# A change to a kernel

A Trainium2 kernel in raw Bass. Each change is traced through the code before it is run; then its result is given, and at the end why.

## The inputs

From the reference program:

~~~python
D_MODEL = 1024
BATCH = 1
SEQ = 256
DEPTH = 1
N_META = 16
GDN_HEADS = 8
GDN_DK = 128
GDN_DV = 128
CONV_WIDTH = 4
CHUNK = 64
ATT_HEADS = 8
ATT_KV_HEADS = 2
ATT_HD = 128
ATT_GROUP = ATT_HEADS // ATT_KV_HEADS
IDX_HEADS = 8
IDX_HD = 64
TOPK_MAX = 256
Q_BLOCK = 128
ROPE_THETA = 10000.0
D_FF = 4 * D_MODEL
EPS = 1e-6
GDN_QK_W = GDN_HEADS * GDN_DK
GDN_V_W = GDN_HEADS * GDN_DV
ATT_Q_W = ATT_HEADS * ATT_HD
ATT_KV_W = ATT_KV_HEADS * ATT_HD
SPLITS = (GDN_QK_W, GDN_QK_W, GDN_V_W, GDN_V_W, GDN_HEADS, GDN_HEADS,
          ATT_Q_W, ATT_KV_W, ATT_KV_W, IDX_HEADS * IDX_HD, IDX_HD, IDX_HEADS,
          D_MODEL, D_MODEL)
N_IN = sum(SPLITS)
DEPTH_2 = 2
N_A_LAYERS = DEPTH_2 // 2
N_B_LAYERS = DEPTH_2 - N_A_LAYERS
RET_HEADS = 4
RET_QK_DIM = D_MODEL // RET_HEADS
RET_V_DIM = 2 * RET_QK_DIM
RET_CHUNK = 128
DIFF_HEAD_DIM = 64
DIFF_HEADS = D_MODEL // (2 * DIFF_HEAD_DIM)
D_FF_2 = ((8 * D_MODEL // 3 + 127) // 128) * 128
CONV_WIDTH_2 = 3
ROPE_BASE = 10000.0
def setup_inputs(seed=0):
    out = dict(first_inputs(seed))
    for name, value in second_inputs(seed + 1).items():
        if name != "x":
            out[name + "_2"] = value
    return out
def setup_inputs(seed=0):
    import zlib
    import numpy as np
    out = dict(_drawn_inputs(seed))
    spreads = {}
    factors = {'post_mlp_norm': 2.693,
     'a_norm_post_2': 4.49,
     'kv_norm_2': 5.011,
     'b_norm_pre_2': 7.735,
     'b_norm_post_2': 63.671,
     'b_subln_2': 58.531,
     'ffn_norm_pre_2': 2.99,
     'ffn_norm_post_2': 4.402,
     'ffn_conv_b_2': 3.004}
    for name, (base, spread) in spreads.items():
        noise = np.random.default_rng([zlib.crc32(name.encode()), seed]).standard_normal(out[name].shape)
        drawn = base * np.exp(spread * noise) if base else spread * noise
        out[name] = __import__('jax').numpy.asarray(drawn.astype(out[name].dtype))
    for name, factor in factors.items():
        out[name] = (out[name] * factor).astype(out[name].dtype)
    return out
~~~

## The kernel

This version passes the check below. Parts that the changes do not touch are left out, as marked.

~~~python
import math
from contextlib import ExitStack
import numpy as np
import concourse.bass as bass
from concourse import mybir
F32 = mybir.dt.float32
F32R = mybir.dt.float32r
ALU = mybir.AluOpType
ACT = mybir.ActivationFunctionType
AX = mybir.AxisListType
P = 128
D = 1024
KT = D // P
NCOL = 256
META = 16
QLO = META - 4
SEQ = 256
T1 = META + SEQ
# ... lines 19 to 29 left out
STREAM = [("small", 1), ("qkv", 12), ("iq", 2), ("av", 1), ("ak", 1), ("aq", 4), ("gb", 4), ("z", 4),
# ... lines 31 to 42 left out
          ("alog", 8), ("dtb", 8), ("lam", 256)]
PCOL = {}
_at = 0
for _name, _count in PARAMS:
    PCOL[_name] = _at
# ... lines 48 to 55 stand in the diff
for _name, _count in CONST1:
    CCOL[_name] = _at
    _at += _count
NC1 = _at
_at = 0
for _name, _count in CONST2:
    CCOL[_name] = _at
    _at += _count
NC2 = _at
# ... lines 65 to 72 stand in the diff
             ("gate", 1), ("hi", 1), ("lo", 1), ("product", 1), ("squares", 1), ("root", 0), ("finish", 0),
             ("gate", 2), ("turn", 0), ("low", 0), ("hi", 2), ("lo", 2),
             ("gate", 3), ("finish", 1), ("hi", 3), ("lo", 3), ("product", 2), ("squares", 2),
             ("gate", 4), ("turn", 1), ("low", 1), ("hi", 4), ("lo", 4),
             ("gate", 5), ("hi", 5), ("lo", 5), ("product", 3), ("squares", 3), ("root", 2), ("finish", 2),
             ("gate", 6), ("turn", 2), ("low", 2), ("hi", 6), ("lo", 6), ("gate", 7), ("finish", 3), ("hi", 7), ("lo", 7)]
DIFF = [("dv", 0), ("dv", 1), ("dk", 0), ("dq", 0), ("dk", 1), ("dq", 1), ("dk", 2), ("dq", 2), ("dk", 3), ("dq", 3),
        ("dv", 2), ("dv", 3)]
STEP_SLOTS = ("iq", "av", "ak", "aq")
GATE_SLOTS = [(name, j) for name in ("gb", "z", "ga") for j in range(4)]
CHUNKS = [(META, P), (META + P, P), (0, META)]
# ... lines 84 to 86 left out
    def link(self, ins):
        ins.then_inc(self.sem, 1)
        self.n = self.n + 1
        self.eng.wait_ge(self.sem, self.n)
def slots(eng, name, step, body=4, chain=None, links=0, lead=0):
# ... lines 92 to 96 left out
        before = chain.n if chain else 0
# ... lines 98 to 106 left out
def program(nc, stream, params, const1, const2, x_in, x_tok, gains, y_out):
    ctx = ExitStack()
    with ctx:
# ... lines 110 to 112 left out
        def at(name, off, shape, dt=F32):
            return nc.alloc_sbuf_tensor_at(name, shape, dt, offset=base + off)
# ... lines 115 to 130 left out
        bcg = nxt("bcg", [P, 2, 17])
# ... lines 132 to 151 left out
        knorm, kroot, kgain, kgrow = (par[:, spare + 17 * n:spare + 17 * n + 17] for n in range(4))
        kmeta = par[0:META, spare + 68:spare + 76]
# ... lines 154 to 159 left out
        B = HB + 8704
# ... lines 161 to 163 left out
        aq = at("aq", B + 43520, [P, 8, SEQ])
        ak = at("ak", B + 51712, [P, 2, T1])
        av = at("av", B + 53888, [P, 3, NCOL])
        iq = at("iq", B + 56960, [P, 4, SEQ])
        ik = at("ik", B + 61056, [P, T1])
        ctmp = at("ctmp", B + 62144, [P, 2, 2, T1])
        lms = (at("lm", B + 62144, [P, 8, T1]), at("lm_b", HB, [P, 8, T1]))
        ibs = (at("ibias", B + 70848, [P, T1]), at("ibias_b", B + 112640, [P, T1]))
# ... lines 172 to 177 stand in the diff
        shi = at("shi", B + 43520, [P, 8, SEQ], F32R)
        slo = at("slo", B + 51712, [P, 8, SEQ], F32R)
        m1 = at("m1", B + 92672, [P, 8, SEQ])
        yo = at("yo", B + 101376, [P, 8, SEQ])
# ... lines 182 to 191 left out
        DEAD = PC + 4 * CCOL["cosa"]
# ... lines 193 to 266 left out
        AUX = [ctx.enter_context(nc.psum_tensor(f"aux{n}", [P, 512], F32)) for n in range(4)]
        def sem(name):
            return ctx.enter_context(nc.semaphore(name))
# ... lines 270 to 288 left out
        def S(name):
            if name not in named:
                named[name] = sem(name)
            return named[name]
        filled = [0] * 4
        USE = {}
        def use(bank, *names):
            for name in names:
                filled[bank] += 1
                USE[name] = (bank, filled[bank])
        def fill(name):
            bank, n = USE[name]
            if n > 1:
                nc.tensor.wait_ge(aux_free[bank], n - 1)
            return AUX[bank]
        def is_full(ins, name):
            ins.then_inc(aux_full[USE[name][0]], 1)
        def full(eng, name):
            bank, n = USE[name]
            eng.wait_ge(aux_full[bank], n)
            return AUX[bank]
        def is_free(ins, name):
            ins.then_inc(aux_free[USE[name][0]], 1)
# ... lines 312 to 315 left out
        def cst(name, rows=P, t=c1, lo=0, n=None):
            a = CCOL[name] + lo
            width = dict(CONST1 + CONST2)[name] - lo if n is None else n
            return t[0:rows, a:a + width]
        ident = cst("ident")
        use(2, "norm_mix")
        use(3, "small_t")
        turn_at = [0]
        def use_next(*names):
# ... lines 325 to 341 stand in the diff
            for hh in range(H1):
                use(hh % 2, f"tr{t}_{hh}")
                if hh % 4 == 3:
                    use(2 + hh // 4, f"pv{t}_{hh // 4}")
# ... lines 346 to 358 left out
        def use_pair(bank, name):
            for g in range(2):
                use(bank + g, f"{name}_{g}")
        for bank, name in ((0, "vt0_0"), (1, "kt0_0"), (2, "vt1_0"), (3, "kt1_0"), (0, "vt1_1"), (1, "kt1_1"),
                           (2, "gb0_0"), (3, "gb1_0"), (0, "gb1_1"), (1, "kk0_0"), (2, "kk1_0"), (3, "qk1_0"),
                           (0, "kk1_1"), (1, "qk1_1")):
            use(bank, name)
        for k in range(3):
            use(k, f"spread1_{k}")
        use_pair(2, "first_x1")
        use_pair(0, "x1_4")
        use(0, "v0_0")
# ... lines 371 to 376 left out
        for bank, name in ((2, "r1_0"), (0, "gb2_0"), (1, "gb2_1"), (3, "r1_1")):
            use(bank, name)
# ... lines 379 to 403 left out
        for hh in range(4):
            use(hh, f"rs{hh}")
        for hh in range(4):
# ... lines 407 to 444 left out
        def mm3(out, s0, kt, cols, hi, lo, start, stop, swap=False):
# ... lines 446 to 453 left out
        def feature_slot(s0, pair, hi, lo, ready=None, t0=0):
# ... lines 455 to 499 left out
        pair_first = {}
# ... lines 501 to 516 left out
        def pe_layer(name, hi, lo, body=4, lead=0, ready=None, pre=None):
# ... lines 518 to 533 left out
            def step(s0, it, j):
# ... lines 535 to 543 left out
                else:
                    feature_slot(s0, u0 % 2, hi, lo, ready=ready if j == 0 else None,
                                 t0=QLO if name == "qkv" and j < 4 else 0).then_inc(slot_done, 1)
# ... lines 547 to 555 left out
        def pe_post_layer(pe, name, hi, lo, ready, kts, count, behind=None, pre=None):
# ... lines 557 to 590 left out
        def turn(pre, kt, c):
# ... lines 592 to 626 left out
        def bc(a, n):
            return a.unsqueeze(1).to_broadcast([a.shape[0], n, a.shape[1]])
# ... lines 629 to 635 left out
        def pair_done(eng, u):
            eng.wait_ge(pair_free[u % 2], u // 2 + 1)
# ... lines 638 to 678 left out
        def pool_body(pool, own):
            pool.wait_ge(S("rope"), 6)
            pool_low(pool, FIRST["gb"], FIRST["gb"] + 1)
            pool.wait_ge(S("rope"), 9)
# ... lines 683 to 766 left out
        def act_layer_out(act, own, name, pre=None):
# ... lines 768 to 796 left out
        def act_body(act, own):
# ... lines 798 to 813 left out
            def conv(s0, it, j):
# ... lines 815 to 818 left out
                for t in range(2):
                    col = (2 * j + t) * 4 + 3 + it * 32
                    t0 = QLO if j < 4 else 0
# ... lines 822 to 826 left out
                nc.scalar.activation(qkv[:, bass.ds(2 * j + 8 * it, 2), t0:T1], ctmp[:, u0 % 2, :, t0:T1], ACT.Silu)\
# ... lines 828 to 848 left out
        def act_attend(act, own):
# ... lines 850 to 852 left out
            is_free(nc.scalar.copy(small[0:META, 2, :], b[0:META, 64:88]), "small_t")
            def squares(w, dst, t0):
                nc.scalar.activation(dst[:, :, t0:T1], qkv[:, 8 * w:8 * w + 8, t0:T1], ACT.Square).then_inc(S("l2sq"), 1)
            squares(1, sqk, 0)
            def decay():
                after(act, "small_t")
                nc.scalar.activation(bg[:, :, 0:8], small[:, :, 0:8], ACT.Sigmoid)
                nc.scalar.activation(aexp[:], pcol("alog", 0, 8), ACT.Exp)
                act.wait_ge(S("g_arg"), 1)
# ... lines 862 to 867 stand in the diff
                if name == "av":
# ... lines 869 to 877 stand in the diff
                W = META + P + t * P
                for hh in range(4 * half, 4 * half + 4):
                    b = full(act, f"idx{t}_{hh}")
                    n = t * H1 + hh
                    if n >= 4:
                        act.wait_ge(S("relu_used"), n - 3)
                    is_free(nc.scalar.activation(irelu[:, hh % 4, 0:W], b[:, 0:W], ACT.Relu), f"idx{t}_{hh}")
            for step in PROJECT:
                if step[0] == "idx":
                    relus(step[1], step[2])
                    if step[2] == 0:
                        load_hi(FIRST[("av", "ak")[step[1]]] + 3, 0)
                elif step[0] == "avt":
                    act.wait_ge(S("pad"), 1)
                    b = full(act, "avt0")
# ... lines 893 to 905 stand in the diff
                    if step == ("iq", 1):
                        decay()
            gates = {"gb": gbs, "z": zs, "ga": gas}
            def gate_out(n, func=ACT.Copy):
                name, j = GATE_SLOTS[n]
                dst = gates[name]
                s, u = FIRST[name] + j, pair_first[name] + j
                act.wait_ge(slot_done, s + 1)
                nc.scalar.activation(dst[:, 2 * j:2 * j + 2], PS[u % 2][:, :, META:T1], func)\
                    .then_inc(pair_free[u % 2], 1)
                load_hi(s + 3, 0)
            def exponentials(t):
                W = META + P + t * P
# ... lines 919 to 925 left out
            after(act, "cum")
# ... lines 927 to 989 left out
        def turned_used(eng, t, hh):
            if hh >= 2 or t:
                t0, done = (t, hh - 2) if hh >= 2 else (t - 1, hh + 6)
                if done % 4 == 3:
                    full(eng, f"pv{t0}_{done // 4}")
                else:
                    eng.wait_ge(S("pv_mm"), pv_count(t0, done))
# ... lines 997 to 1005 left out
        def act_gdn(act, own):
# ... lines 1007 to 1040 left out
            nc.scalar.activation(gas[:, 6:8], PS[u % 2][:, :, META:T1], ACT.Sigmoid).then_inc(pair_free[u % 2], 1)
# ... lines 1042 to 1072 left out
            nc.scalar.activation(gss[:], gss[:], ACT.Sqrt, scale=1.0 / P).then_inc(S("ngroot"), 1)
# ... lines 1074 to 1080 left out
        def act_second(act, own):
# ... lines 1082 to 1138 left out
            def exponentials(n):
                for t in (1, 0):
                    W = P + t * P
# ... lines 1142 to 1264 left out
        def dve_layer_out(dve, own, name, pre=None):
# ... lines 1266 to 1269 left out
            def residual(c, lo, hi):
                nc.vector.scalar_tensor_tensor(ht[:, c, lo:hi], yt[:, c, lo:hi], rc[:, c:c + 1], ht[:, c, lo:hi],
                                               ALU.mult, ALU.add).then_inc(S("h_" + tag), 1)
# ... lines 1273 to 1363 left out
        def dve_body(dve, own):
# ... lines 1365 to 1367 left out
            pair_done(dve, 0)
# ... lines 1369 to 1371 left out
            def conv(s0, it, j):
                u0 = pair_first["qkv"] + j
                dve.wait_ge(S("conv_tap"), j + 1 + 4 * it)
                t0 = QLO if j < 4 else 0
                for tap in (2, 1, 0):
                    sh = 3 - tap
                    for t in range(2):
                        col = (2 * j + t) * 4 + tap + it * 32
                        ins = nc.vector.scalar_tensor_tensor(
                            ctmp[:, u0 % 2, t, t0 + sh:T1], PS[u0 % 2][:, t, t0:T1 - sh], pdyn("conv", col),
                            ctmp[:, u0 % 2, t, t0 + sh:T1], ALU.mult, ALU.add)
# ... lines 1383 to 1386 left out
            slots(dve, "qkv", conv, chain=own, links=2, lead=4)
            dve.wait_ge(c1_in, 16)
            dve.wait_ge(S("conv_silu"), 12)
            todo = list(rotations())
# ... lines 1391 to 1396 stand in the diff
                after(dve, name)
                own.link(nc.vector.tensor_tensor(x, x, bc(cst(c, lo=t0, n=W), n), ALU.mult))
                nc.vector.tensor_tensor(x, x, ctmp[:, 0, 0:n, 0:W], ALU.add).then_inc(S("rope"), 1)
                dve.wait_ge(S("rope"), step + 1)
            def scores(t, half):
                W = META + P + t * P
                for hh in range(4 * half, 4 * half + 4):
                    after(dve, f"idx{t}_{hh}")
# ... lines 1405 to 1408 left out
                    if hh == 0:
                        ins = nc.vector.scalar_tensor_tensor(iscore[:, 0:W], irelu[:, hh % 4, 0:W], w,
                                                             cst("past", lo=t * T1, n=W), ALU.mult, ALU.add)
                    else:
                        ins = nc.vector.scalar_tensor_tensor(iscore[:, 0:W], irelu[:, hh % 4, 0:W], w, iscore[:, 0:W],
                                                             ALU.mult, ALU.add)
                    ins.then_inc(S("relu_used"), 1)
            def top_bias(t, between=None):
                W = META + P + t * P
                past = cst("past", lo=t * T1, n=W)
                ibias = ibs[t]
                dve.wait_ge(S("relu_used"), t * H1 + H1)
                for n in range(ROUNDS):
                    if between and n == ROUNDS - 1:
                        between()
                    own.link(nc.vector.max(top8[:], iscore[:, 0:W]))
                    own.link(nc.vector.match_replace(iscore[:, 0:W], top8[:], iscore[:, 0:W], TAKEN))
                own.link(nc.vector.scalar_tensor_tensor(ibias[:, 0:W], iscore[:, 0:W], TAKEN, eps[:, 2:3].to_broadcast([P, W]),
                                                        ALU.is_equal, ALU.mult))
                own.link(nc.vector.scalar_tensor_tensor(ibias[:, 0:W], ibias[:, 0:W], -BIG, past, ALU.add, ALU.add))
            def decay_argument():
                after(dve, "small_t")
                nc.vector.tensor_tensor(gtmp[:, 0], small[:, :, 8:16], bc(pcol("dtb", 0, 8), 3), ALU.add)\
# ... lines 1432 to 1440 left out
            def decay_meta():
                b = full(dve, "sel")
                is_free(nc.vector.tensor_tensor(gtmp[:, 1], wide(b[:, 0:24], 8), bc(cst("head"), 3), ALU.mult), "sel")
                after(dve, "sel")
                nc.vector.tensor_reduce(bcg[:, :, 16:17], gtmp[:, 1, 0:2], AX.X, ALU.add)
                nc.vector.tensor_reduce(knorm[:, 16:17].unsqueeze(2), gtmp[:, 1, 2:3], AX.X, ALU.add).then_inc(S("bcg"), 1)
                dve.wait_ge(S("bcg"), 1)
                own.link(nc.vector.reciprocal(kgain, knorm))
                nc.vector.tensor_tensor(kgain, kgain, bcg[:, 0], ALU.mult).then_inc(S("kgain"), 1)
            def key_norms():
                b = full(dve, "l2t")
                nc.vector.tensor_scalar(kmeta, b[0:META, 40:48], EPS, None, ALU.add)
                nc.vector.tensor_scalar(gqn[:], wide(b[:, 0:32], 16)[:, :, 0:8], EPS, P * P * EPS, ALU.add, ALU.mult)
                is_free(nc.vector.tensor_scalar(knorm[:, 0:16].rearrange("p (c n) -> p c n", n=8),
                                                wide(b[:, 0:32], 16)[:, :, 8:16], EPS, None, ALU.add), "l2t")
            def decay_sums():
                b = full(dve, "cum")
# ... lines 1458 to 1460 left out
                is_free(nc.vector.tensor_tensor(ktsc[:, 8:9], b[:, 28:29], gcum[:, 16:17], ALU.subtract), "cum")
# ... lines 1462 to 1465 left out
            for step in PROJECT:
                if step == ("iq", 0):
                    load_lo(FIRST["ak"], 0)
                elif step[0] == "rot":
# ... lines 1470 to 1472 left out
                elif step[0] == "idx":
                    scores(step[1], step[2])
                elif step[0] == "l2t":
                    key_norms()
# ... lines 1477 to 1483 stand in the diff
            for t in range(2):
                W = META + P + t * P
                lm = lms[t]
                for hh in range(H1):
                    b = full(dve, f"log{t}_{hh}")
                    is_free(nc.vector.scalar_tensor_tensor(lm[:, hh, 0:W], b[:, 0:W], ATT_SCALE, ibs[t][:, 0:W],
                                                           ALU.mult, ALU.add), f"log{t}_{hh}")
# ... lines 1491 to 1494 left out
            for t in range(2):
                W = META + P + t * P
# ... lines 1497 to 1505 left out
            for t in range(2):
                for hh in range(1, H1, 2):
# ... lines 1508 to 1514 left out
                    is_free(nc.vector.tensor_copy(pT[0:META, 1, 2], b[0:META, 2 * P:3 * P]), f"tr{t}_{hh}")
            after(dve, "pv1_1")
            nc.vector.tensor_copy(mkv[:, 0].rearrange("p (h c) -> p h c", c=META), qkv[:, 8:16, 0:META])
            nc.vector.tensor_copy(mkv[:, 1].rearrange("p (h c) -> p h c", c=META), qkv[:, 16:24, 0:META])\
# ... lines 1519 to 1524 left out
            for j in range(4):
# ... lines 1526 to 1531 left out
                nc.vector.tensor_tensor(merged[:, a], merged[:, a], m1[:, a], ALU.add).then_inc(S("merged"), 1)
# ... lines 1533 to 1555 left out
        def dve_gdn(dve, own):
# ... lines 1557 to 1563 left out
            def tokens(s, g):
                b = full(dve, f"kt{s}_{g}")
                dst = ktok if s else kt0
# ... lines 1567 to 1606 left out
                        ins = nc.vector.tensor_tensor(als[a][:, w], ats[a][:, w], bc(cst("levels", n=P), w.stop - w.start),
                                                      ALU.mult)
# ... lines 1609 to 1683 left out
            levels = lambda n: cst("levels", lo=(n - FIRST_LEVEL + 1) * P, n=P)
# ... lines 1685 to 1766 left out
            nc.vector.tensor_tensor(gss[:], gss[:], gqn[:], ALU.add).then_inc(S("ngsum"), 1)
            dve.wait_ge(S("ngroot"), 1)
            own.link(nc.vector.reciprocal(gss[:], gss[:]))
            for g in range(2):
                a = slice(4 * g, 4 * g + 4)
                for s, src in ((1, on[:, 0, a]), (2, wide(AUX[USE[f"o2_{g}"][0]][:], P))):
                    r = gss[:, s - 1, a].unsqueeze(2).to_broadcast([P, 4, P])
                    ins = nc.vector.tensor_tensor(on[:, s - 1, a], src, r, ALU.mult)
# ... lines 1775 to 1790 left out
        def low_after(j):
            load_lo(FIRST["wbd"] + j + 3, 0)
        def rotations():
            yield "rot_ik", ik[:].unsqueeze(1), T1, "cosi", "sini", 0
# ... lines 1795 to 1803 stand in the diff
            after(dve, "rstd_ret")
            nc.vector.tensor_tensor(rcs[:, 0], cst("rcos", t=c2), rstd[:, 0:SEQ], ALU.mult)
            own.link(nc.vector.tensor_tensor(rcs[:, 1], cst("rsin", t=c2), rstd[:, 0:SEQ], ALU.mult))
            cos, sin = rcs[:, 0], rcs[:, 1]
            for name, dst in (("rq", rq), ("rk", rk)):
                for j in range(4):
# ... lines 1810 to 1812 left out
                    nc.vector.tensor_tensor(rt1[:], x, bc(cos, 2), ALU.mult)
                    nc.vector.tensor_tensor(rt2[:], x, bc(sin, 2), ALU.mult).then_inc(pair_free[u % 2], 1)
                    pair_done(dve, u)
                    nc.vector.tensor_tensor(dst[:, 2 * j], rt1[:, 0], rt2[:, 1], ALU.subtract)
                    own.link(nc.vector.tensor_tensor(dst[:, 2 * j + 1], rt1[:, 1], rt2[:, 0], ALU.add))
# ... lines 1818 to 1820 left out
            for hh in range(4):
                b = full(dve, f"rs{hh}")
                dec = cst("decay", t=c2, lo=hh * SEQ, n=SEQ)
                nc.vector.tensor_tensor(rp[:, hh, 0:SEQ], b[:, 0:SEQ], dec, ALU.mult)
                is_free(nc.vector.tensor_tensor(rp[:, hh, SEQ:384], b[:, SEQ:384], dec[:, 0:P], ALU.mult), f"rs{hh}")
            def finish(hh):
# ... lines 1827 to 1830 left out
                for j in (2 * hh, 2 * hh + 1):
                    pair_done(dve, pair_first["rg"] + j)
# ... lines 1833 to 1855 left out
            def project(name, j):
                dst = dk if name == "dk" else dq
# ... lines 1858 to 1862 left out
            def masked(n):
                for t in (1, 0):
                    W = P + t * P
                    past = cst("past2", t=c2, lo=t * SEQ, n=W)
# ... lines 1867 to 1876 left out
            def difference(n, between=()):
# ... lines 1878 to 1881 left out
                for t in range(2):
                    W = P + t * P
# ... lines 1884 to 1889 left out
                for hh in (2 * n, 2 * n + 1):
                    for t in range(2):
                        W = P + t * P
# ... lines 1893 to 1917 left out
            nc.vector.tensor_reduce(lamt[:, 0:2].unsqueeze(2), am[:, 0:2, 0:64], AX.X, ALU.add).then_inc(S("lam"), 1)
# ... lines 1919 to 1997 left out
        def pe_body(pe):
# ... lines 1999 to 2006 left out
            for c, (t0, m) in enumerate(CHUNKS):
                ins = nc.tensor.transpose(b[0:m, 32 * c:32 * c + 24], smf[0:24, t0:t0 + m], ident[0:24, 0:24])
            is_full(ins, "small_t")
            todo = list(rotations())
            def project(name, j):
# ... lines 2012 to 2014 left out
                if name in ("av", "ak"):
# ... lines 2016 to 2019 left out
            def feature_part(s, pair, k0, k1):
                for kt in range(k0, k1):
                    for t in range(2):
                        ins = mm3(PS[pair][:, t, META:T1], s, kt, slice(t * P, t * P + P), xhi[:, kt, META:T1],
                                  xlo[:, kt, META:T1], kt == 0, kt == KT - 1)
                return ins
            def values_turned():
                pair_done(pe, pair_first["av"])
                banks = [fill(f"avt{n}") for n in range(2)]
                for c, (t0, m) in enumerate(CHUNKS):
                    b, o = (banks[0], c * NCOL) if c < 2 else (banks[1], 0)
                    for t in range(2):
                        ins = nc.tensor.transpose(b[0:m, o + t * P:o + t * P + P], avf[:, t, t0:t0 + m], ident)
                    if c:
                        is_full(ins, f"avt{c - 1}")
            def gate_part(n, k0, k1):
                name, j = GATE_SLOTS[n]
                s, u = FIRST[name] + j, pair_first[name] + j
                if k0 == 0:
                    slot_in(s, 0)
                    pair_in(u, 0, 0)
                ins = feature_part(s, u % 2, k0, k1)
                if k1 == KT:
# ... lines 2043 to 2057 stand in the diff
                is_full(ins, name)
            def index_scores(t, half):
                W = META + P + t * P
                pe.wait_ge(S("rope"), 3)
                for hh in range(4 * half, 4 * half + 4):
                    b = fill(f"idx{t}_{hh}")
                    r = slice(64 * (hh % 2), 64 * (hh % 2) + 64)
                    is_full(nc.tensor.matmul(b[:, 0:W], iq[r, hh // 2, t * P:t * P + P], ik[r, 0:W], start=True,
                                             stop=True), f"idx{t}_{hh}")
            def decay_meta():
                pe.wait_ge(S("bg"), 1)
                b = fill("sel")
                nc.tensor.matmul(b[:, 0:16], cst("spread", META), bg[0:META, 2, :], start=True, stop=True)
                after(pe, "l2t")
                is_full(nc.tensor.matmul(b[:, 16:24], cst("spread", META), kmeta, start=True, stop=True), "sel")
            def head_rows():
                after(pe, "l2sum")
                b = fill("l2t")
                for c, (t0, m) in enumerate(CHUNKS):
                    ins = nc.tensor.transpose(b[0:m, 16 * c:16 * c + 16], rhead[0:16, t0:t0 + m], ident[0:16, 0:16])
                is_full(ins, "l2t")
            def decay_sums():
                pe.wait_ge(S("bcg"), 1)
                b = fill("cum")
                g = bcg[:, 1]
                nc.tensor.matmul(b[:, 0:16], cst("upper"), g[:, 0:16], start=True, stop=True)
                nc.tensor.matmul(b[:, 16:17], cst("upper16"), g[:, 16:17], start=True, stop=True)
                nc.tensor.matmul(b[:, 20:28], ones[:], g[:, 0:8], start=True, stop=True)
                is_full(nc.tensor.matmul(b[:, 28:29], cst("ones16"), g[:, 16:17], start=True, stop=True), "cum")
            def logits(t, h0, h1):
                W = META + P + t * P
                for hh in range(h0, h1):
                    b = fill(f"log{t}_{hh}")
                    is_full(nc.tensor.matmul(b[:, 0:W], aq[:, hh, t * P:t * P + P], ak[:, hh // 4, 0:W], start=True,
# ... lines 2092 to 2102 stand in the diff
                    values_turned()
                elif step[0] == "sel":
                    decay_meta()
                elif step[0] == "cum":
# ... lines 2107 to 2115 stand in the diff
            logits(0, 4, 6)
            gate_part(0, 6, 7)
            logits(0, 6, 8)
            gate_part(0, 7, 8)
            for q in range(4):
                logits(1, 2 * q, 2 * q + 2)
                gate_part(1, q, q + 1)
            gate_part(1, 4, 8)
            gate_part(2, 0, 8)
            for t in range(2):
                for hh in range(H1 + 1):
                    if hh % 4 == 0 and hh < H1:
                        pe.wait_ge(S("prob"), 2 * t + hh // 4 + 1)
                    if hh < H1:
                        b = fill(f"tr{t}_{hh}")
                        for c, (t0, m) in enumerate(CHUNKS):
                            if c == 1 and t == 0:
                                continue
                            ins = nc.tensor.transpose(b[0:m, c * P:c * P + P], lms[t][:, hh, t0:t0 + m], ident)
                        is_full(ins, f"tr{t}_{hh}")
                        gate_part(3 + t, hh, hh + 1)
                    if hh:
# ... lines 2138 to 2140 left out
                        b = fill(name) if g % 4 == 0 else AUX[USE[name][0]]
                        cs = [c for c in range(3) if t or c != 1]
                        for c in cs:
                            ins = nc.tensor.matmul(b[:, (g % 4) * P:(g % 4) * P + P],
                                                   av[:, c, (g // 4) * P:(g // 4) * P + P], pT[:, g % 2, c],
                                                   start=c == 0, stop=c == 2)
                        if g % 4 == 3:
                            is_full(ins, name)
                        else:
                            ins.then_inc(S("pv_mm"), 1)
            gate_part(5, 0, 4)
# ... lines 2152 to 2186 left out
        def feat(s, base, q):
            if s == 0:
                return mkv[:, base // 8 - 1]
            t0 = META + (s - 1) * P
# ... lines 2191 to 2226 left out
        def pe_gdn(pe):
# ... lines 2228 to 2362 left out
            for n in range(4):
                pe.wait_ge(S("ngon"), n // 2 + 1)
                after(pe, f"o2_{n // 2}")
                b = fill(f"ng{n}")
                for q in range(2):
                    for s in range(2):
# ... lines 2369 to 2382 stand in the diff
            pair_in(u0, it, 2)
            for c in range(2):
                ins = token_slot(s0, PS[u0 % 2][:, c, 0:NCOL], hi, lo, slice(0, NCOL), P, c * P)
            ins.then_inc(slot_done, 1)
        def pe_tokens(pe, name, hi, lo):
            slots(pe, name, lambda s0, it, j: pe_token_slot(name, s0, it, j, hi, lo))
        def pe_second(pe):
# ... lines 2390 to 2395 left out
            for hh in range(4):
                b = fill(f"rs{hh}")
# ... lines 2398 to 2402 left out
                is_full(ins, f"rs{hh}")
            def product(hh):
                after(pe, f"rs{hh}")
                for j in (2 * hh, 2 * hh + 1):
                    pair_done(pe, pair_first["rv" if hh else "ra"] + j - (2 if hh else 0))
                banks = [fill(f"ro{hh}_{t}") for t in range(2)]
                ins = nc.tensor.matmul(banks[0][:], rp[:, hh, 0:P], rv[:, hh, 0], start=True, stop=True)
                is_full(ins, f"ro{hh}_0")
                nc.tensor.matmul(banks[1][:], rp[:, hh, P:SEQ], rv[:, hh, 0], start=True, stop=False)
                ins = nc.tensor.matmul(banks[1][:], rp[:, hh, SEQ:384], rv[:, hh, 1], start=False, stop=True)
                is_full(ins, f"ro{hh}_1")
            def heads_back(hh):
                for t in range(2):
                    after(pe, f"ro{hh}_{t}")
                    b = fill(f"rw{hh}_{t}")
# ... lines 2418 to 2427 left out
            def project(name, j, halves=(0, 1)):
                i = DIFF.index((name, j))
                s, u = FIRST["dx"] + i, pair_first["dx"] + i
                if 0 in halves:
                    slot_in(s, 0)
                    pair_in(u, 0, 0)
                    if name == "dq":
                        pe.wait_ge(aux_free[USE["turn_diff3"][0]], USE["turn_diff3"][1])
# ... lines 2436 to 2446 left out
            def scores(n):
                for name in ("dk", "dq"):
                    pair_done(pe, pair_first["dx"] + DIFF.index((name, n)))
                for t in (1, 0):
                    W = P + t * P
# ... lines 2452 to 2572 left out
def tiles_of(v):
    return np.ascontiguousarray(v.reshape(-1, P).T)
def slots_of(w):
    k, n = w.shape
    if k % D:
        w = np.concatenate([w, np.zeros((-k % D, n), w.dtype)])
        k = w.shape[0]
    return w.reshape(k // D, KT, P, n // NCOL, NCOL).transpose(3, 0, 2, 1, 4).reshape(-1, P, KT, NCOL)
def halves_of(w):
    w = np.concatenate([w, np.zeros((-w.shape[0] % 512, D), w.dtype)])
    return w.reshape(-1, 4, P, 2, 512).transpose(3, 0, 2, 1, 4).reshape(-1, P, KT, NCOL)
def mixed_of(k, q, v):
    s = {"dk": slots_of(k), "dq": slots_of(q), "dv": slots_of(v)}
    return np.stack([s[name][j] for name, j in DIFF])
def turned_halves_of(w):
    return halves_of(w).reshape(2, 2, P, KT, NCOL).transpose(1, 0, 2, 3, 4).reshape(-1, P, KT, NCOL)
def pairs_of(w):
    g, u = w[:, :FF2].reshape(D, FT2, P), w[:, FF2:].reshape(D, FT2, P)
    return slots_of(np.stack([g, u], 2).reshape(D, 2 * FF2))
def constants():
    f = np.float32
    i = np.arange(P)
    same16 = (i[:, None] // 16) == (i[None, :] // 16)
    up = i[:, None] <= i[None, :]
    c = {"ident": np.eye(P), "window": np.tile(np.arange(32) == 15, (P, 1)), "upper": up, "upper16": up & same16, "ones16": same16,
         "spread": (i[:, None] == i[None, :] % 16), "head": i[:, None] // 16 == np.arange(8)[None, :]}
# ... lines 2599 to 2602 left out
        col = i[None, :] // b
        lev.append(-((col % 2 == 1) & (i[:, None] // b == col - 1)).astype(f))
    c["levels"] = np.concatenate(lev, 1)
    pos = np.arange(T1, dtype=f)
    for tag, dim in (("a", 128), ("i", 64)):
# ... lines 2608 to 2618 stand in the diff
    inv = (f(1.0) / (f(10000.0) ** np.linspace(0.0, 1.0, P, dtype=f))).astype(f)
    ang = inv[:, None] * p2[None, :]
    c["rcos"], c["rsin"] = np.cos(ang), np.sin(ang)
    log_gamma = np.log1p(-np.power(2.0, -5.0 - np.arange(4)))
    rel = p2[None, :] - i[:, None]
    c["decay"] = np.concatenate([np.where(rel >= 0, np.exp(lg * np.maximum(rel, 0)) / 16.0, 0.0) for lg in log_gamma], 1)
    c["past2"] = np.concatenate([np.where(p2[None, :] <= (t * P + i)[:, None], 0.0, -BIG) for t in range(2)], 1)
    return (np.concatenate([np.asarray(c[n], f) for n, _ in CONST1], 1),
            np.concatenate([np.asarray(c[n], f) for n, _ in CONST2], 1))
def laid_out(v):
    w = v["w_in"][0]
    at = np.cumsum([0, 1024, 1024, 1024, 1024, 8, 8, 1024, 256, 256, 512, 64, 8, 1024, 1024])
    gq, gk, gv, gz, gb, ga, aq, ak, av, iq, ik, iw, gate_a, gate_b = (w[:, a:b] for a, b in zip(at[:-1], at[1:]))
    small = np.concatenate([ik, ik, gb, ga, iw, np.zeros((D, NCOL - 152), w.dtype)], 1)
    ain = v["a_w_in_2"][0]
    kv = v["w_kv_2"]
    parts = {"small": small, "qkv": w[:, 0:3072], "iq": iq, "av": av, "ak": ak, "aq": aq, "z": gz, "ga": gate_a,
# ... lines 2636 to 2640 left out
    for name, count in STREAM:
        if name[:2] == "fu":
            s = pairs_of(v["ffn_w_up_2"][int(name[2])])
        elif name == "dx":
            s = mixed_of(kv[:, 0:1024], v["b_w_q_2"][0], kv[:, 1024:2048])
        elif name == "do":
            s = turned_halves_of(parts[name])
        elif name in ("wout", "down", "ro"):
            s = halves_of(parts[name])
        elif name in ("fd0", "fd1"):
# ... lines 2651 to 2655 left out
    cols = {"pre_mix": tiles_of(v["pre_mix_norm"][0]),
# ... lines 2657 to 2661 left out
            "alog": np.tile(v["a_log"][0][None], (P, 1)), "dtb": np.tile(v["dt_bias"][0][None], (P, 1)),
            "lam": np.tile(v["b_lambda_2"][0].reshape(1, 256), (P, 1))}
# ... lines 2664 to 2671 left out
    return {"gains": np.tile(np.stack(post)[:, None], (1, P, 1)),
# ... lines 2673 to 2686 left out
~~~

## The check

Each version is built for the chip and then run in the instruction-level simulator with its race detector on. The run must end, and the outputs must be finite and agree with the reference within bounds. A version can fail by a data race, a semaphore race, a deadlock, NaN or inf, wrong values, a read of memory that it has not written, or a refusal by the build. The simulator fills memory that was never written with NaN and refuses most reads of bytes that still belong to an earlier tile.

## Change 1, to the kernel above

~~~diff
--- before.py
+++ after.py
@@ -48,8 +48,7 @@
     _at += _count
 NPAR = _at
 CONST1 = [("ident", 128), ("window", 32), ("upper", 128), ("upper16", 128), ("ones16", 128), ("spread", 128), ("head", 8),
-          ("levels", 4 * 128), ("cosa", T1), ("sina", T1), ("cosi", T1), ("sini", T1), ("turna", 128),
-          ("turni", 128), ("past", 2 * T1)]
+          ("levels", 4 * 128), ("cosa", T1), ("sina", T1), ("cosi", T1), ("sini", T1), ("turni", 128), ("past", 2 * T1)]
 CONST2 = [("rcos", SEQ), ("rsin", SEQ), ("decay", 4 * SEQ), ("past2", 2 * SEQ)]
 CCOL = {}
 _at = 0
@@ -65,8 +64,9 @@
 NLEVEL = 7
 FIRST_LEVEL = 4
 BLOCK = 1 << FIRST_LEVEL
-PROJECT = [("rot", 0), ("iq", 0), ("iq", 1), ("rot", 1), ("rot", 2), ("av", 0), ("idx", 0, 0), ("lo", "aq", 0), ("lo", "aq", 1),
-           ("l2", 0), ("idx", 0, 1), ("l2t", 0), ("sel", 0), ("ak", 0), ("avt", 0), ("top", 0), ("cum", 0), ("idx", 1, 0), ("lo", "aq", 2), ("rot", 3), ("rot", 4),
+PROJECT = [("rot", 0), ("iq", 0), ("iq", 1), ("rot", 1), ("rot", 2), ("av", 0), ("idx", 0, 0), ("lo", "aq", 0),
+           ("l2", 0), ("idx", 0, 1), ("lo", "aq", 1), ("l2", 1), ("l2t", 0), ("ak", 0), ("avt", 0), ("top", 0),
+           ("sel", 0), ("idx", 1, 0), ("cum", 0), ("lo", "aq", 2), ("rot", 3), ("rot", 4),
            ("aq", 0), ("idx", 1, 1), ("lo", "aq", 3), ("aq", 1), ("rot", 5), ("top", 1), ("aq", 2), ("rot", 6), ("aq", 3),
            ("rot", 7)]
 RETENTION = [("gate", 0), ("hi", 0), ("lo", 0), ("product", 0), ("squares", 0),
@@ -172,6 +172,8 @@
         iscore = at("iscore", B + 71936, [P, T1])
         iwork = at("iwork", B + 73024, [P, T1])
         irelu = at("irelu", B + 74112, [P, 4, T1])
+        akr = at("akr", B + 67584, [P, 2, T1])
+        aqr = at("aqr", B + 82560, [P, 8, SEQ])
         zs = at("zs", B + 76288, [P, 8, SEQ])
         gas = at("gas", B + 84480, [P, 8, SEQ])
         gbs = at("gbs", B + 92672, [P, 8, SEQ])
@@ -325,17 +327,21 @@
             for name in names:
                 use(turn_at[0] % 4, name)
                 turn_at[0] += 1
-        ROT = ["rot_ik", "rot_iq0", "rot_iq1", "rot_ak0", "rot_ak1"] + [f"rot_aq{n}" for n in range(4)]
+        ROT = ["rot_ik", "rot_iq0", "rot_iq1"]
         for step in PROJECT:
             if step[0] == "rot":
-                use_next(ROT[step[1]])
+                if step[1] < 3:
+                    use_next(ROT[step[1]])
+            elif step == ("idx", 0, 1):
+                others = [b for b in range(4) if b != USE["l2sum"][0]]
+                for hh in range(4, 8):
+                    use(others[hh % 3], f"idx0_{hh}")
             elif step[0] == "idx":
                 use_next(*[f"idx{step[1]}_{hh}" for hh in range(4 * step[2], 4 * step[2] + 4)])
             elif step[0] == "avt":
                 use_next("avt0", "avt1")
-            elif step[0] in ("l2", "l2t", "sel", "cum"):
+            elif step[0] in ("l2t", "sel", "cum") or step == ("l2", 0):
                 use_next({"l2": "l2sum"}.get(step[0], step[0]))
-        use_next(ROT[8])
         for t in range(2):
             use_next(*[f"log{t}_{hh}" for hh in range(H1)])
         for t in range(2):
@@ -862,6 +868,9 @@
                 own.link(nc.scalar.activation(gtmp[:, 1], gtmp[:, 0], ACT.Abs))
                 own.link(nc.scalar.activation(gtmp[:, 1], gtmp[:, 1], ACT.Exp, scale=-1.0))
                 nc.scalar.activation(gtmp[:, 1], gtmp[:, 1], ACT.Ln, bias=ones[:, 0:1]).then_inc(S("g_ln"), 1)
+            def exchange(dst, src, name):
+                for lo in (0, 64):
+                    act.dma_start(dst[lo:lo + 64], src[64 - lo:P - lo]).then_inc(S(name), 16)
             def project_out(name, j):
                 s, u = FIRST[name] + j, pair_first[name] + j
                 act.wait_ge(slot_done, s + 1)
@@ -869,9 +878,14 @@
                     nc.scalar.copy(avf[:], PS[u % 2][:, :, 0:T1]).then_inc(pair_free[u % 2], 1)
                 elif name == "ak":
                     nc.scalar.copy(ak[:], PS[u % 2][:, :, 0:T1]).then_inc(pair_free[u % 2], 1)
+                    pair_done(act, u)
+                    exchange(akr[:], ak[:], "swap_ak")
                 else:
                     dst = iq if name == "iq" else aq
                     nc.scalar.copy(dst[:, 2 * j:2 * j + 2], PS[u % 2][:, :, META:T1]).then_inc(pair_free[u % 2], 1)
+                    if name == "aq":
+                        pair_done(act, u)
+                        exchange(aqr[:, 2 * j:2 * j + 2], aq[:, 2 * j:2 * j + 2], f"swap_aq{j}")
                 if name not in ("av", "ak"):
                     load_hi(s + 3, 0)
             def relus(t, half):
@@ -893,13 +907,13 @@
                     is_free(nc.scalar.copy(av[:, 0:2], wide(b[:], NCOL)), "avt0")
                     b = full(act, "avt1")
                     is_free(nc.scalar.copy(av[0:META, 2], b[0:META, 0:NCOL]), "avt1")
-                elif step[0] == "l2":
+                elif step[0] == "cum":
+                    act.wait_ge(S("bcg"), 1)
+                    own.link(nc.scalar.activation(kroot, knorm, ACT.Sqrt))
+                elif step == ("l2", 1):
                     b = full(act, "l2sum")
                     is_free(nc.scalar.copy(rhead[0:16, 0:T1], b[0:16, 0:T1]), "l2sum")
                 elif step[0] in STEP_SLOTS:
-                    if step[0] == "ak":
-                        act.wait_ge(S("bcg"), 1)
-                        own.link(nc.scalar.activation(kroot, knorm, ACT.Sqrt))
                     project_out(step[0], step[1])
                     if step == ("iq", 0):
                         squares(0, sqq, META)
@@ -1391,6 +1405,13 @@
             def rotate(step):
                 name, x, W, c, sn, t0 = todo[step]
                 n = x.shape[1]
+                if step > 2:
+                    dve.wait_ge(S("swap_ak" if step < 5 else f"swap_aq{step - 5}"), 32)
+                    nc.vector.tensor_tensor(name, name, bc(cst(sn, lo=t0, n=W), n), ALU.mult)
+                    own.link(nc.vector.tensor_tensor(x, x, bc(cst(c, lo=t0, n=W), n), ALU.mult))
+                    nc.vector.tensor_tensor(x, x, name, ALU.add).then_inc(S("rope"), 1)
+                    dve.wait_ge(S("rope"), step + 1)
+                    return
                 b = full(dve, name)
                 is_free(nc.vector.tensor_tensor(ctmp[:, 0, 0:n, 0:W], wide(b[:, 0:n * W], W),
                                                 bc(cst(sn, lo=t0, n=W), n), ALU.mult), name)
@@ -1477,7 +1498,7 @@
                 elif step[0] == "sel":
                     decay_meta()
                 elif step[0] == "top":
-                    top_bias(step[1], between=None if step[1] else decay_sums)
+                    top_bias(step[1], between=decay_sums if step[1] else None)
                 elif step[0] == "lo":
                     low_of(step[1], step[2])
             rotate(8)
@@ -1795,9 +1816,9 @@
             for n in range(2):
                 yield f"rot_iq{n}", iq[:, 2 * n:2 * n + 2], SEQ, "cosi", "sini", META
             for n in range(2):
-                yield f"rot_ak{n}", ak[:, n:n + 1], T1, "cosa", "sina", 0
+                yield akr[:, n:n + 1], ak[:, n:n + 1], T1, "cosa", "sina", 0
             for n in range(4):
-                yield f"rot_aq{n}", aq[:, 2 * n:2 * n + 2], SEQ, "cosa", "sina", META
+                yield aqr[:, 2 * n:2 * n + 2], aq[:, 2 * n:2 * n + 2], SEQ, "cosa", "sina", META
         def dve_second(dve, own):
             dve_idle_layer("ra")
             dve.wait_ge(c2_in, 16)
@@ -2043,15 +2064,11 @@
                     ins.then_inc(slot_done, 1)
             def rotation(step):
                 name, x, W, c, sn, t0 = todo[step]
-                turn = cst("turni" if c == "cosi" else "turna")
+                turn = cst("turni")
                 if name == "rot_ik":
                     pair_done(pe, 0)
-                elif name[:6] == "rot_iq":
+                else:
                     pair_done(pe, pair_first["iq"] + int(name[6:]))
-                elif name[:6] == "rot_ak":
-                    pair_done(pe, pair_first["ak"])
-                else:
-                    pair_done(pe, pair_first["aq"] + int(name[6:]))
                 b = fill(name)
                 for n in range(x.shape[1]):
                     ins = nc.tensor.matmul(b[:, n * W:n * W + W], turn, x[:, n], start=True, stop=True)
@@ -2092,11 +2109,12 @@
                                              stop=True), f"log{t}_{hh}")
             for step in PROJECT:
                 if step[0] == "rot":
-                    rotation(step[1])
+                    if step[1] < 3:
+                        rotation(step[1])
                 elif step[0] == "idx":
                     index_scores(step[1], step[2])
                 elif step[0] == "l2":
-                    pe_head_sums(pe)
+                    pe_head_sums(pe, step[1])
                 elif step[0] == "l2t":
                     head_rows()
                 elif step[0] == "avt":
@@ -2107,9 +2125,7 @@
                     decay_sums()
                 elif step[0] in STEP_SLOTS:
                     project(step[0], step[1])
-            gate_part(0, 0, 2)
-            rotation(8)
-            gate_part(0, 2, 5)
+            gate_part(0, 0, 5)
             pe.wait_ge(S("rope"), 9)
             logits(0, 0, 4)
             gate_part(0, 5, 6)
@@ -2369,14 +2385,16 @@
                         ins = nc.tensor.transpose(b[:, q * SEQ + s * P:q * SEQ + s * P + P], on[:, s, 2 * n + q], ident)
                 is_full(ins, f"ng{n}")
                 branch(3, 4 + n, 5 + n)
-        def pe_head_sums(pe):
-            b = fill("l2sum")
-            pe.wait_ge(S("l2sq"), 2)
-            for n in (*range(8, 16), *range(8)):
+        def pe_head_sums(pe, part):
+            if part == 0:
+                pe.wait_ge(S("l2sq"), 2)
+            b = AUX[USE["l2sum"][0]] if part else fill("l2sum")
+            for n in (*range(13, 16), *range(8)) if part else range(8, 13):
                 src, t0 = (sqk, 0) if n >= 8 else (sqq, META)
                 a = CCOL["window"] + 15 - n
                 ins = nc.tensor.matmul(b[0:16, t0:T1], c1[:, a:a + 16], src[:, n % 8, t0:T1], start=n == 8, stop=n == 7)
-            is_full(ins, "l2sum")
+            if part:
+                is_full(ins, "l2sum")
         def pe_token_slot(name, s0, it, j, hi, lo):
             u0 = pair_first[name] + j
             slot_in(s0, it)
@@ -2608,11 +2626,11 @@
         inv = (f(10000.0) ** (-np.arange(0, dim, 2, dtype=f) / f(dim))).astype(f)
         ang = pos[None, :] * inv[i % (dim // 2)][:, None]
         c["cos" + tag], c["sin" + tag] = np.cos(ang), np.sin(ang)
-        turn = np.zeros((P, P), f)
-        for m in range(P):
-            lo = m % dim < dim // 2
-            turn[m + dim // 2 if lo else m - dim // 2, m] = -1.0 if lo else 1.0
-        c["turn" + tag] = turn
+    c["sina"] = np.where((i < 64)[:, None], -c["sina"], c["sina"])
+    c["turni"] = np.zeros((P, P), f)
+    for m in range(P):
+        lo = m % 64 < 32
+        c["turni"][m + 32 if lo else m - 32, m] = -1.0 if lo else 1.0
     past = [np.where(pos[None, :] <= (META + t * P + i)[:, None], 0.0, -BIG) for t in range(2)]
     c["past"] = np.concatenate(past, 1)
     p2 = np.arange(SEQ, dtype=f)
~~~

### Trace

1. Hunks in the diff's order.
- `CONST1` drops `turna`, so later constants in `c1` shift down by 128 columns.
- `PROJECT` is reordered: `l2` is split in two, `sel` moves after `top 0`, `cum` moves after `idx 1 0`.
- New SBUF views `akr` (B+67584) and `aqr` (B+82560).
- AUX bank table: only three `rot` names remain, `idx0_4..7` get explicit banks, and `l2` takes a bank once.
- ACT: `exchange` issues two DMAs per source on `swap_ak` or `swap_aq{j}`. The `kroot` square root moves to the `cum` step, and the `rhead` copy to `("l2", 1)`.
- DVE: `rotate` gets a branch for step > 2, and `decay_sums` moves from `top 0` to `top 1`.
- `rotations()` yields APs in place of names for steps 3 to 8.
- PE: `rotation` runs for three steps only, `pe_head_sums` has two parts, and `rotation(8)` is gone.
- Constants: the sign goes into `sina`, and only `turni` is built.

2. Does the exchange compute the same rotation? For `lo = 0`, `dst[0:64]` takes `src[64:128]`. For `lo = 64`, `dst[64:128]` takes `src[0:64]`. The old `turna` gave -x[m+64] for m < 64 and +x[m-64] above. Negating `sina` for i < 64 supplies the same sign. The new `turni` repeats the old rule for dim 64. Values agree.

3. Are the swap DMAs ordered? The ACT copy increments `pair_free`, `pair_done(act, u)` waits for it, then both DMAs issue. DVE waits for 32, the full count of two DMAs on one semaphore. The Trainium skill's DMA page says only the full count means that the data has landed, and 32 is the full sum of two. The in-place `x` multiply comes after that wait, so both source reads are over. Each `swap_aq{j}` has its own semaphore. Step 5 uses `swap_aq0`, step 8 `swap_aq3`.

4. DVE chain in `rotate`: `name*sin`, then `x*cos` with `own.link`, then the add. The link waits for the second multiply. The first was issued before it on a strict FIFO engine, and `rcs[:, 0]` followed by a linked `rcs[:, 1]` has the same shape. The shapes are [P,1,272] or [P,2,256] with matching constants. All operands are in SBUF and start at partition 0, so they are legal.

5. Space under the new views. `akr` takes 2·272·4 = 2176 bytes, B+67584 to B+69760. `ctmp` ends at B+66496 and `ibias` starts at B+70848, so neither is touched. `lm` covers `akr`, but DVE writes `lm` only after `rotate(8)`. `aqr` takes 8192 bytes, B+82560 to B+90752. `irelu` ends at B+78464. `zs` and `gas` overlap `aqr`, but slots z and ga are projected by PE after `rope` 9. The places of `sqq`, `sqk`, `avf` and `rhead` are in lines left out, so nothing is concluded about them.

6. The split head sums. Part 0 does n = 8..12 with start at n = 8; part 1 does 13..15, 0..7 with stop at 7. `fill` is called in part 0 only, and `is_full` in part 1 only. The `idx0_4..7` matmuls run in between, so do they avoid the bank? This needs the bank table.

7. Bank table by hand from `turn_at = 0`: `rot_ik` 0, `rot_iq0` 1, `rot_iq1` 2; `idx0_0..3` take 3, 0, 1, 2; `l2sum` takes 3, leaving `turn_at` at 8. `others` = [0, 1, 2], so `idx0_4..7` take 1, 2, 0, 1. The open group in bank 3 is untouched, and that question closes. Next `l2t` takes 0, `avt0` 1, `avt1` 2, `sel` 3; `idx1_0..3` take 0, 1, 2, 3; `cum` (turn 16) takes 0; `idx1_4..7` (turns 17 to 20) take 1, 2, 3, 0.

8. Fill order on PE follows the same list. Up to `sel`: `l2t` in bank 0 waits for `idx0_6` to be freed by an ACT relu. `sel` in bank 3 waits for `l2sum`, freed at ACT's `("l2", 1)`. PE `sel` waits for `bg` and for `l2t`, which DVE frees in `key_norms`, earlier in its order. DVE `sel` then raises `bcg`. These progress.

9. `idx 1 0`: the relus for n = 8..11 need `relu_used` 5 to 8, all given by t = 0 scores. `cum` on PE waits for `bcg` 1 and for `idx1_0` freed by ACT. Both come. ACT at `cum` waits for `bcg` 1 and computes `kroot`, which also progresses. PE fills `cum` in bank 0 and signals full.

10. Who frees `cum`? The printed releasing line is in `decay_sums`: `is_free(nc.vector.tensor_tensor(ktsc[:, 8:9], ...), "cum")`. It is now called by `top_bias(step[1], between=decay_sums if step[1] else None)`, so only inside `top 1`, in its last round. In `PROJECT`, `top 1` comes after `("idx", 1, 1)`.

11. What does `idx 1 1` need? PE calls `fill("idx1_7")`. Its bank is 0, and the use directly before it in that bank is `cum`. `fill` does `wait_ge(aux_free[bank], n - 1)`, which counts every earlier use of bank 0, `cum` included. With `cum` unreleased the count stands at n - 2 and PE stops there.

12. Can DVE reach `top 1` without `idx1_7`? DVE runs `("idx", 1, 1)` first: `scores(1, 1)` goes through hh = 4..7, and at hh = 7 it does `after(dve, "idx1_7")`. That bank is released only by ACT's relu of `idx1_7`, behind `full(act, "idx1_7")`, which PE must signal. The body of `after` is left out, but `top_bias` also waits for `relu_used` = 16 before its rounds and hence before `between`. The last of those increments is the `idx1_7` score. Either way `decay_sums` is unreachable.

13. The cycle: PE at `idx1_7` waits for DVE to free `cum`; DVE in `scores(1, 1)` waits for ACT; ACT in `relus(1, 1)` waits for PE. Could hidden uses shift the banks? `turn_at` moves only in `use_next`, whose callers up to `idx1_7` are all in the printed loop, and a fixed offset in `filled` cancels. In the earlier version `cum` was released in `top 0`, before any t = 1 index score on DVE, so this edge did not exist.

14. Other places, briefly. Likely `lo aq 1` needs only what `av` frees, and PE has passed that. The `lo aq 2` load comes after the `aq2` high load in ACT's `idx 1 0`. PE's wait for `rope` 9 would be met by nine rotates, but the run stops sooner.

15. Weighing: the exchange, constants and head sums hold on the printed lines. The SBUF places of a few buffers stay unseen and could hide a race, which is only a possibility. The bank 0 cycle between `cum` and `idx1_7` is met on every schedule, since each engine's order is fixed. The forecast is a hang during the projection phase, with PE, ACT and DVE waiting on each other.

Verdict before the run: it deadlocks (chance of passing: 3 in 100).

### Result

The version deadlocked.

~~~text
DeadlockException: Deadlock detected!
simulate(): machine quiescent with 9 timeline(s) still parked — deadlock:
  Core 0: ACT waits for PE, PE waits for ACT.
  The program has branches, so an instruction said to be still to come may never run.
  Core 0: ACT is stuck at I-790 (EventSemaphore, just before kernel.py:898): aux_full0 (Sem109) is 6 and must be >= 7. PE I-5842 (Matmult, kernel.py:2082) would add 1, but PE is stuck at it; 55 more instructions would add to it.
  Core 0: PE is stuck at I-5842 (Matmult, kernel.py:2082): aux_free0 (Sem113) is 5 and must be >= 6. ACT I-791 (Activation, kernel.py:898) would add 1, but comes 1 instruction after I-790, where ACT is stuck; 56 more instructions would add to it.
  Core 0: DVE is stuck at I-2972 (EventSemaphore, just before kernel.py:1434): aux_free0 (Sem113) is 5 and must be >= 7. ACT I-791 (Activation, kernel.py:898) would add 1, but comes 1 instruction after I-790, where ACT is stuck; 56 more instructions would add to it.
  Core 0: SP is stuck at I-12709 (FusedRegOps, just before kernel.py:665): slot_done (Sem106) is 18 and must be >= 19. PE I-5892 (Matmult, kernel.py:458) would add 1, but comes 49 instructions after I-5842, where PE is stuck; 134 more instructions would add to it.
  Core 0: PL is stuck at I-269 (EventSemaphore, just before kernel.py:680): rope (Sem131) is 5 and must be >= 6. DVE I-2981 (TensorTensor, kernel.py:1412) would add 1, but comes 6 instructions after I-2972, where DVE is stuck; 3 more instructions would add to it.
~~~

## Trying a fix

Steps 10 to 13 found it. `aux_free0` stands at 5: the missing sixth release is that of `cum`. PE's `idx1_7` needs 6, so ACT lacks its seventh `aux_full0` and DVE its seventh release. The repair keeps `idx1_4` to `idx1_7` off the bank of `cum`.

~~~diff
--- before.py
+++ after.py
@@ -333,8 +333,9 @@
                 if step[1] < 3:
                     use_next(ROT[step[1]])
-            elif step == ("idx", 0, 1):
-                others = [b for b in range(4) if b != USE["l2sum"][0]]
+            elif step[0] == "idx" and step[2] == 1:
+                held = USE["cum" if step[1] else "l2sum"][0]
+                others = [b for b in range(4) if b != held]
                 for hh in range(4, 8):
-                    use(others[hh % 3], f"idx0_{hh}")
+                    use(others[hh % 3], f"idx{step[1]}_{hh}")
             elif step[0] == "idx":
                 use_next(*[f"idx{step[1]}_{hh}" for hh in range(4 * step[2], 4 * step[2] + 4)])
~~~

The four scores take banks 2, 3, 1 and 2, each released by an ACT relu, so DVE reaches `top 1` and frees `cum` before the logits. `turn_at` is 17 instead of 21, the same modulo 4, so later banks stay. Left-out buffer places, and the space after `DEAD` now that `turna` is gone, could still hide a race or wrong values behind the deadlock. These are possibilities only, so a pass is more likely than not. Chance of passing: 77 in 100.

The patched version passed the check.

The run confirms that the wait cycle is gone and that nothing behind it fails the check; the patched version was not run on a chip. The patch cures the fault and leaves `decay_sums` in `top 1`. It gives up one bank for four scores: `idx1_7` now shares bank 2 with `idx1_4` and waits for its relu. Calling `decay_sums` at DVE's `cum` step is another place to mend, not run, which would give up that move.

## Why change 1 failed

The deciding rule is in the code: `fill` lets PE refill a bank only after all its earlier uses are released. Before the change `decay_sums` ran inside `top 0`, ahead of every t = 1 score on DVE, so the release of `cum` depended on none of them. The waits are in the program, so a chip would hang too (not run).

The trace in hindsight. Steps 10 to 13 decided it, and they hold; the table in step 7 recounts correctly up to `idx1_7`.

Step 14's "`lo aq 1` needs only what `av` frees" rests on the left-out `low_of` and does not hold: the slot of `aq 1` takes the place that `iq 1` frees, and its high load comes after ACT's relus of `idx 0 0`; PE has passed `iq 1` too. Step 5 left the places of `sqq`, `sqk`, `avf` and `rhead` open. Step 12 did not have the body of `after`; the message shows DVE parked on a release count of bank 0.

The first run settles the cycle and nothing later. The patched version leaves the exchange and its views as they are and passes, so no further fault there showed in the simulator.

To carry over. When a bank's release is moved later in one engine's order, list the bank's next uses in order and check that the releasing engine needs none of them to reach the release. Where waits count releases, the engine named in the message may not be the one that owes the missing release.
